# A change to a kernel

A Trainium2 kernel in raw Bass. Each change is traced through the code before it is run; then its result is given, and at the end why.

## The inputs

From the reference program:

~~~python
D_MODEL = 1024
BATCH = 1
SEQ = 512
DEPTH = 2
CHUNK = 64
REC_CHUNK = 16
Q_BLOCK = 128
N_MEM = 256
EPS = 1e-6
MASK_VALUE = -1e30
LB_FLOOR = 1e-30
MLA_HEADS = 4
MLA_Q_LORA = 256
MLA_KV_LORA = 256
MLA_NOPE = 128
MLA_ROPE = 64
MLA_V = 128
MLA_QK = MLA_NOPE + MLA_ROPE
ROPE_THETA = 10000.0
GLA_HEADS = 4
GLA_DK = 32
GLA_DV = 64
GLA_GATE_RANK = 16
GLA_TAU = 16.0
HGRN_HEADS = 4
HGRN_DK = 64
HGRN_DV = 64
D_MIX = MLA_HEADS * MLA_V + GLA_HEADS * GLA_DV + HGRN_HEADS * HGRN_DV
IN_SIZES = (
    MLA_Q_LORA, MLA_KV_LORA, MLA_ROPE,
    GLA_HEADS * GLA_DK, GLA_HEADS * GLA_DK, GLA_HEADS * GLA_DV,
    GLA_GATE_RANK, GLA_HEADS * GLA_DV,
    HGRN_HEADS * HGRN_DK, HGRN_HEADS * HGRN_DK,
    HGRN_HEADS * HGRN_DV, HGRN_HEADS * HGRN_DV,
)
P_IN = sum(IN_SIZES)
CA_HEADS = 4
CA_HEAD_DIM = 128
D_FF = 2816
CONV_WIDTH = 3
kernel_name = 'hybrid_mla_gla_hgrn2_memory_convglu'
~~~

The reference program's inputs, by name, type and shape:

~~~text
x: float32 [1, 512, 1024]
mem: float32 [1, 256, 1024]
positions: int32 [1, 512]
norm_mix: float32 [2, 1024]
w_in: float32 [2, 1024, 2384]
mla_q_lat_norm: float32 [2, 256]
w_q_up: float32 [2, 256, 768]
mla_kv_lat_norm: float32 [2, 256]
w_kv_up: float32 [2, 256, 1024]
mla_q_norm: float32 [2, 192]
mla_k_norm: float32 [2, 192]
gla_w_gate: float32 [2, 16, 128]
gla_b_gate: float32 [2, 128]
gla_out_norm: float32 [2, 64]
hgrn_lb_logits: float32 [2, 256]
hgrn_out_norm: float32 [2, 64]
w_mix_out: float32 [2, 1024, 1024]
norm_ca: float32 [2, 1024]
norm_mem: float32 [2, 1024]
w_ca_q: float32 [2, 1024, 512]
w_ca_kv: float32 [2, 1024, 1024]
ca_q_norm: float32 [2, 128]
ca_k_norm: float32 [2, 128]
w_ca_out: float32 [2, 512, 1024]
norm_ffn: float32 [2, 1024]
w_ffn_in: float32 [2, 1024, 5632]
ffn_conv_w: float32 [2, 3, 2816]
ffn_conv_b: float32 [2, 2816]
w_ffn_out: float32 [2, 2816, 1024]
~~~

## The kernel

This version passes the check below. Parts that the changes do not touch are left out, as marked.

~~~python
def build_trunk(nc, A, out):
    import concourse.bass as bass
    from concourse import mybir
    from contextlib import ExitStack
    import math
    import numpy as np
    f32, f32r, bf16 = mybir.dt.float32, mybir.dt.float32r, mybir.dt.bfloat16
    i32, u8 = mybir.dt.int32, mybir.dt.uint8
    ACT, ALU, AX = mybir.ActivationFunctionType, mybir.AluOpType, mybir.AxisListType
    P = 128
    DEPTH, D, P_IN = A["w_in"].shape
    SEQ = A["x"].shape[1]
    NM = A["mem"].shape[1]
    NT, KD, MT = SEQ // P, D // P, NM // P
    QL, KVL = A["w_q_up"].shape[1], A["w_kv_up"].shape[1]
    NH = 4
    NOPE = VD = P
    QK = A["w_q_up"].shape[2] // NH
    ROPE = QK - NOPE
# ... lines 20 to 30 left out
    C_BQ = C_ROPE + ROPE
# ... lines 32 to 40 left out
    ROPE_LR = ROPE + RANK
# ... lines 42 to 63 left out
    def rope_lr_parts(l, dst):
        d = dst[:, 0:KD * ROPE_LR].rearrange("p (k c) -> p k c", k=KD)
        for c0, c, n in ((0, C_ROPE, ROPE), (ROPE, C_LR, RANK)):
# ... lines 67 to 107 left out
    def half_of(name, w, nk_all, half, k0=0):
# ... lines 109 to 111 left out
    for half in range(2):
        half_of("mix", A["w_mix_out"], KD, half)
    def ckv_parts(half, n):
        def parts(l, dst):
            for k in range(2):
                r0 = (2 * n + k) * P
                src = A["w_ca_kv"][l, r0:r0 + P, :].rearrange("p (h two x) -> p h two x", two=2, x=P)[:, :, half, :]
# ... lines 119 to 127 left out
    for half in range(2):
# ... lines 129 to 133 left out
        for half in range(2):
# ... lines 135 to 137 left out
    with ExitStack() as ctx:
# ... lines 139 to 151 left out
        cos, sin = sb("cos", [P, NT, ROPE // 2]), sb("sin", [P, NT, ROPE // 2])
# ... lines 153 to 174 left out
        kr_rot, kr_tok = place("kr_rot", R6, [P, NT, ROPE]), place("kr_tok", R6 + 1, [P, NT, ROPE])
        rot_tab, r_diag = place("rot_tab", R6 + 8, [P, 8, NT, ROPE // 2]), place("r_diag", R6 + 12, [P, NT, P])
# ... lines 177 to 188 left out
        kT_r, kT_l = place("kT_r", R3, [P, NH, SEQ], f32r), place("kT_l", R3 + 8, [P, 2, SEQ], f32r)
# ... lines 190 to 233 left out
        ang = place("ang", R4 + 4, [P, NT, ROPE // 2])
        turns_i = place("turns_i", R4 + 5, [P, NT, ROPE // 2], i32)
        turns = place("turns", R4 + 6, [P, NT, ROPE // 2])
        over = place("over", R4 + 7, [P, NT, ROPE // 2])
        freq = place("freq", R4 + 8, [P, ROPE // 2])
        pairs = place("pairs", R4 + 9, [P, len(LEVELS), P // 2])
        pb = [ctx.enter_context(nc.psum_tensor(f"bank{i}", [P, 512], f32)) for i in range(8)]
        names = """lo_split hi_split slab_used spread_in mem_in rows_t gains_ready chain_v chain_a chain_p
            hT_mm h_in h_sq_done h_sq_sum r_cols_mm hk_mm hk_evac x_hi_done x_lo_done r_done r_diag_done r_mm r_bc_done
            lat_mm lat_evac lat_sq_done lat_sq_sum lat_hi_done lat_lo_done lat_ss_mm r_lat_done
            rope_mm rope_lr_done rope_t rope_evac q_mm q_evac k_mm k_evac v_mm v_evac qk_ss qk_r qk_done qkT_mm qkT_evac qkT_lo
# ... lines 245 to 251 left out
        S = {n: ctx.enter_context(nc.semaphore(n)) for n in names}
# ... lines 253 to 293 left out
        def odd_blocks(a, m):
            return a.rearrange("p f (b two m) -> p f b two m", two=2, m=m)[:, :, :, 1, :]
        PER_LAYER = dict(
            lo_split=NS, hi_split=NS, spread_in=16 * (1 + len(spread_of)), mem_in=16 * MT, zeroed=5, pair_prod=1, lat_sq_sum=2, tab_done=8,
            qk_prod=1, scores_base=2 * NT, decays_done=len(BLOCKS), k_level=2 * len(BLOCKS), h_sq_done=3 * KD, h_sq_sum=3, r_cols_mm=2, rope_mm=1, lat_mm=4,
            r_mm=2, feat_mm=len(FEATS), lat_ss_mm=1, rope_t=1, q_mm=2 * NT, k_mm=NT, v_mm=NT, tok_mm=2 * NT, qkT_mm=4 * NT,
# ... lines 300 to 302 left out
            k_evac=NT, v_evac=NT, qk_r=2 * NT, tok_evac=2 * NT, f_sig=1, q_silu=1, qkT_evac=4 * NT, gate_exp=1, gate_done=1,
# ... lines 304 to 306 left out
            lat_lo_done=4, feat_evac=len(FEATS), qkT_lo=2 * NT, qk_ss=2 * NT, qk_done=2 * NT, kr_done=1, q_scaled=1, gate_min=1, score_max=20,
# ... lines 308 to 310 left out
        def past(layer, name):
            return layer * PER_LAYER[name]
        with nc.Block() as block:
            arrivals, total = [], [0] * RAW
            @block.sync
            def _(sp):
# ... lines 317 to 331 left out
                for layer in range(DEPTH):
                    for i, (nk, cols, src) in enumerate(slabs):
                        gi = layer * NS + i
                        if i == slab_at["q_up", 0]:
                            sp.dma_start(w_gate[ROPE:ROPE_LR, :], A["gla_w_gate"][layer]).then_inc(S["spread_in"], 16)
# ... lines 337 to 355 left out
                for half in range(2):
                    for t in range(NT):
                        sp.wait_ge(S["h_added"], DEPTH * PER_LAYER["h_added"] - NT * (2 - half) + t + 1)
                        c = slice(half * HALF, (half + 1) * HALF)
                        sp.dma_start(out[0, t * P:(t + 1) * P, c], h_tok[:, t, c]).then_inc(stored, 16)
                sp.wait_ge(stored, 16 * 2 * NT)
            def block_decays(pool, layer):
                pool.wait_ge(S["qkT_mm"], past(layer, "qkT_mm") + 4 * NT)
                pool.wait_ge(S["gate_done"], past(layer, "gate_done") + 1)
                for li, m in enumerate(BLOCKS):
                    d = block_decay(m, slice(0, P), slice(0, 3)).rearrange("p f (b two) -> p f b two", two=2)
                    pool.tensor_tensor(block_decay(2 * m, slice(0, P), slice(0, 3)), d[:, :, :, 0], d[:, :, :, 1], ALU.mult
                                       ).then_inc(S["decays_done"], 1)
                    pool.wait_ge(S["decays_done"], past(layer, "decays_done") + li + 1)
            def pair_products(pool, layer):
                pool.wait_ge(S["q_level"], past(layer, "q_level") + 2)
                pool.wait_ge(S["diag_mm"], past(layer, "diag_mm") + 1)
                pairs_of_ = [a[:, :, :].rearrange("p f (b two) -> p f b two", two=2) for a in (qk, Q, K, decay)]
# ... lines 374 to 376 left out
                for f in (slice(0, 1), slice(1, 3)):
                    pool.tensor_tensor(even[2][:, f], even[2][:, f], odd[3][:, f], ALU.mult).then_inc(S["k_level"], 1)
            def score_base(pool, x):
                v = small[:, DIAG:DIAG + 16 * NT].rearrange("p (two n e) -> p n e two", two=2, n=NT)
                for n in range(NT):
                    pool.tensor_tensor((scores_g, scores_h)[x][:, n].rearrange("p h (c two) -> p h c two", two=2),
                                       pair_eye[:, :].rearrange("p (c two) -> p c two", two=2).unsqueeze(1).to_broadcast([P, NH, P // 2, 2]),
# ... lines 384 to 392 left out
            def recurrences(pool, layer):
# ... lines 394 to 398 left out
                for li, m in enumerate(LEVELS):
                    for x, f in enumerate((slice(0, 1), slice(1, 3))):
                        pool.wait_ge(S["sweep_mm"], past(layer, "sweep_mm") + 4 * li + 2 * (x + 1))
                        d = block_decay(m, slice(0, P), f).rearrange("p f (b two) -> p f b two", two=2)[:, :, :, 1:2]
                        k = K[:, f, :].rearrange("p f (b two m) -> p f b two m", two=2, m=m)[:, :, :, 0, :]
# ... lines 404 to 412 left out
            def _(pool):
# ... lines 414 to 418 left out
                eyes = [a[:, :].rearrange("p (c two) -> p c two", two=2) for a in (pair_eye, ident)]
# ... lines 420 to 438 left out
                for layer in range(DEPTH):
                    for i, (nk, cols, _) in enumerate(slabs):
# ... lines 441 to 446 left out
                        if i == slab_at["kv_up", 1]:
                            pool.wait_ge(S["spread_in"], past(layer, "spread_in") + 16 * (1 + len(spread_of)))
                            pool.wait_ge(S["tables_done"], 2)
                            for z, name in enumerate(("mla_q_norm", "mla_k_norm")):
                                g1, g2 = (spread_col(name)[:, x:x + ROPE // 2].unsqueeze(1).to_broadcast([P, NT, ROPE // 2])
                                          for x in (NOPE, NOPE + ROPE // 2))
# ... lines 453 to 460 left out
                        if i == slab_at["cig", 0]:
                            pool.wait_ge(S["qkT_mm"], past(layer, "qkT_mm") + 4 * NT)
# ... lines 463 to 474 left out
            def _(pe):
# ... lines 476 to 484 left out
                for layer in range(DEPTH):
# ... lines 486 to 577 left out
                    def token_group(names, b0, cols, x, k0, ready, done, evac, nt=NT, before={}, x2=None, k2=None, opened=False, turned=False):
                        nk_all = sum(slabs[slab_at[n]][0] for n in names)
                        k = 0
                        for i, n in enumerate(names):
# ... lines 582 to 584 left out
                            for kk in range(slabs[slab_at[n]][0]):
# ... lines 586 to 588 left out
                                for t in range(nt):
                                    if k == 0 and not opened:
                                        claim(b0 + t)
                                    c = slice(t * P, (t + 1) * P)
# ... lines 593 to 671 left out
                    for t in range(NT):
                        mm = pe.transpose(pb[6][:, t * ROPE:(t + 1) * ROPE], rope_lr[0:ROPE, t * P:(t + 1) * P], ident[0:ROPE, 0:ROPE])
# ... lines 674 to 681 left out
                    for n in range(1, len(FEATS)):
                        feature_chunk(("feat", n), n % 4, 0, S["feat_mm"], (S["feat_evac"], past(layer, "feat_evac") + n + 1))
                        if n == 2:
                            claim(7)
                            pe.wait_ge(S["spread_in"], past(layer, "spread_in") + 16 * (1 + len(spread_of)))
                            mark(pe.matmul(pb[7][:, :], w_gate[ROPE:ROPE_LR, :], rope_lr[ROPE:ROPE_LR, :], start=True, stop=True), S["gate_mm"])
                            freed[7] = (S["gate_min"], past(layer, "gate_min") + 1)
                    def transpose_qk(z, ts):
                        src = (q_tok, k_tok)[z]
                        for t in ts:
                            pe.wait_ge(S["qk_done"], past(layer, "qk_done") + z * NT + t + 1)
                            b = 2 * (t % 2)
                            claim(b)
                            for hd in range(NH):
                                mm = pe.transpose(pb[b][:, hd * P:(hd + 1) * P], src[:, t, PAIR * (hd // 2) + P * (hd % 2):][:, 0:P], ident[:, :])
                            mark(mm, S["qkT_mm"])
                            freed[b] = (S["qkT_evac"], past(layer, "qkT_evac") + 2 * (z * NT + t) + 1)
                            claim(b + 1)
                            for r in range(2):
                                mm = pe.transpose(pb[b + 1][:, r * P:(r + 1) * P], src[:, t, PAIR * r + 2 * NOPE:PAIR * (r + 1)], ident[:, :])
                            mark(mm, S["qkT_mm"])
                            freed[b + 1] = (S["qkT_lo"], past(layer, "qkT_lo") + z * NT + t + 1)
                    def tok_unit(name, group, k, ts, after=lambda p: None):
                        wh, wl = use((name, k // 2))
                        for t in ts:
                            if k == 0:
                                claim(4 + t)
                            mm = product(pb[4 + t][:, 0:TOK_COLS], (x_hi[:, k, t * P:(t + 1) * P], x_lo[:, k, t * P:(t + 1) * P]),
                                         (wh[:, k % 2, :], wl[:, k % 2, :]), k == 0, k == KD - 1, lambda p: after(3 * (t - ts[0]) + p))
                            if k == KD - 1:
                                last = mark(mm, S["tok_mm"])
                                freed[4 + t] = (S["tok_evac"], past(layer, "tok_evac") + group * NT + t + 1)
                        if k % 2 and ts[-1] == NT - 1:
                            released[layer * NS + slab_at[name, k // 2]] = \
                                last if k == KD - 1 else mark(mm, S["cig_half" if (name, k) == ("cig", 3) else "slab_used"])
                    for k in range(KD):
                        tok_unit("bvr", 0, k, range(NT))
                        if k in (1, 3):
                            transpose_qk(0, (k - 1, k))
                        if k in (5, 6):
                            transpose_qk(1, (2 * k - 10, 2 * k - 9))
                    def diagonals(pair, p):
                        if p == 0:
                            claim(3)
                            if pair:
                                pe.wait_ge(S["pair_prod"], past(layer, "pair_prod") + 1)
                            else:
                                pe.wait_ge(S["qk_prod"], past(layer, "qk_prod") + 1)
                        for j in (2 * p, 2 * p + 1):
                            n, f = j // 3, j % 3
                            c, hs = (8 * n, slice(0, NH)) if f == 0 else (8 * n + NH + 2 * (f - 1), slice(NH, NH + 2))
                            mm = pe.matmul(pb[3][:, c:c + hs.stop - hs.start], qk[:, f, n * P:(n + 1) * P], head_of[:, hs],
                                           start=True, stop=True)
                        if p == 5:
                            mark(mm, S["diag_mm"])
                            freed[3] = (S["diag_evac"], past(layer, "diag_evac") + pair + 1)
                    def dense_between(i):
                        first = sum(CIG_UNITS.get(j, 0) for j in range(i))
                        for u in range(first, first + CIG_UNITS.get(i, 0)):
                            ts = (2 * (u % 2), 2 * (u % 2) + 1)
                            if i in (3, 7):
                                tok_unit("cig", 1, u // 2, ts, lambda p: diagonals(i == 7, p))
                            else:
                                tok_unit("cig", 1, u // 2, ts)
                    pe.wait_ge(S["qkT_evac"], past(layer, "qkT_evac") + 4 * NT)
                    pe.wait_ge(S["qkT_lo"], past(layer, "qkT_lo") + 2 * NT)
                    pe.wait_ge(S["v_evac"], past(layer, "v_evac") + NT)
                    def mla_score(o, hd, t, n):
                        pe.matmul(o, qT_n[:, hd, t * P:(t + 1) * P], kT_n[:, hd, 0:n], start=True, stop=False)
                        pe.matmul(o, qT_r[:, hd, t * P:(t + 1) * P], kT_r[:, hd, 0:n], start=False, stop=False)
                        rows_ = slice(ROPE * (hd % 2), ROPE * (hd % 2 + 1))
                        return pe.matmul(o, qT_r[rows_, hd, t * P:(t + 1) * P], kT_l[rows_, hd // 2, 0:n], start=False, stop=True)
                    attend(0, MLA_BANKS, MLA_GROUPS, mla_score, lambda t: (t + 1) * P, lambda n: n * P,
                           lambda n, hd: v_tok[:, n, hd * VD:(hd + 1) * VD], [probsT], probs, between=dense_between)
                    mixed = [0]
                    def mix_units(where):
                        for u in range(mixed[0], mixed[0] + MIX_UNITS[where]):
                            k, c = u // NT, u % NT
                            wh, wl = use(("mix", 0, k // 2))
                            if k == 0:
                                claim(4 + c)
                            if c == 0:
                                pe.wait_ge(S["pv_lo"], past(layer, "pv_lo") + k + 1)
                            mm = product(pb[4 + c][:, :], (wh[:, k % 2, c * P:(c + 1) * P], wl[:, k % 2, c * P:(c + 1) * P]),
                                         (ya_hi[:, k, :], ya_lo[:, k, :]), k == 0, False)
                            if k % 2 and c == NT - 1:
                                released[layer * NS + slab_at["mix", 0, k // 2]] = mark(mm, S["slab_used"])
                        mixed[0] += MIX_UNITS[where]
                    for li, m in enumerate(LEVELS):
                        for x in range(2):
                            pe.wait_ge(S["qx_done"], past(layer, "qx_done") + 2 * li + x + 1)
                            pe.wait_ge(S["k_level"], past(layer, "k_level") + 2 * li + x + 1)
                            for n in range(NT):
                                b = 2 * x + n // 2
                                if n % 2 == 0:
                                    claim(b)
                                bank = pb[b][:, (n % 2) * 256:(n % 2 + 1) * 256].rearrange("p (h c m) -> p h c m", h=NH, m=m)
                                q = Qx[x][li % 2][:, :, n * P:(n + 1) * P].rearrange("p h (c two m) -> p h c two m", two=2, m=m)
                                parts = [(2 * m * c, m, slice(c, c + 1)) for c in range(P // (2 * m))] if m >= 32 else \
                                    [(0, P, slice(0, P // (2 * m)))]
                                for j, nj, cs in parts:
                                    for f in range(1 + x):
                                        hs = slice(0, NH) if x == 0 else slice(2 * f, 2 * f + 2)
                                        mm = pe.matmul(bank[j:j + nj, hs, cs, :], K[:, x + f, n * P + j:n * P + j + nj],
                                                       q[:, hs, cs, 1, :], start=True, stop=True)
                                if n % 2:
                                    mark(mm, S["sweep_mm"])
                                    freed[b] = (S["swept"], past(layer, "swept") + 4 * li + b + 1)
                        mix_units("sweep")
                    pe.wait_ge(S["k_level"], past(layer, "k_level") + 2 * len(BLOCKS))
                    for f in range(3):
                        claim(f)
                        for n in range(NT):
                            mm = pe.transpose(pb[f][:, n * P:(n + 1) * P], K[:, f, n * P:(n + 1) * P], ident[:, :])
                        mark(mm, S["khat_t"])
                        freed[f] = (S["khat_evac"], past(layer, "khat_evac") + f + 1)
                    mix_units("k_hat")
                    pe.wait_ge(S["tok_evac"], past(layer, "tok_evac") + 2 * NT)
                    for n in range(NT - 1):
                        b = U_BANKS[n]
                        claim(b)
                        pe.wait_ge(S["khat_evac"], past(layer, "khat_evac") + 3)
                        pe.matmul(pb[b][:, 0:256], k_hat[:, 0, n, :], bv_tok[:, n, 0:256], start=True, stop=True)
                        for f in range(2):
                            mm = pe.matmul(pb[b][:, 256 + f * P:256 + (f + 1) * P], k_hat[:, 1 + f, n, :],
                                           ci_tok[:, n, f * P:(f + 1) * P], start=True, stop=True)
                        mark(mm, S["u_mm"])
                        freed[b] = (S["state_done"], past(layer, "state_done") + n + 1)
                    for n in range(NT):
# ... lines 811 to 816 left out
                        if n:
                            pe.wait_ge(S["state_done"], past(layer, "state_done") + n)
                            for f in range(3):
                                c = slice(0, 256) if f == 0 else slice(P + f * P, 2 * P + f * P)
# ... lines 821 to 917 left out
            def _(act_):
# ... lines 919 to 928 left out
                def gains_in(r0, r1, n):
                    act_.wait_ge(S["rows_t"], n)
                    act_.activation(gains_all[:, :, r0:r1], pb[6][:, 0:DEPTH * P].rearrange("p (l r) -> p l r", l=DEPTH)[:, :, 0:r1 - r0],
                                    ACT.Copy).then_inc(S["gains_ready"], 1)
# ... lines 933 to 935 left out
                for layer in range(DEPTH):
                    def split_through(i):
                        while nsplit[0] <= min(i, DEPTH * NS - 1):
# ... lines 939 to 943 left out
                            act_.activation(w_hi[k % SPLIT][:, 0:n], raw[k % RAW][:, 0:n], ACT.Copy).then_inc(S["hi_split"], 1)
# ... lines 945 to 951 left out
                    def norm(w, name, ks):
                        for k in ks:
                            act_.wait_ge(S["h_added"], past(layer, "h_added") + (w - 1 if w < 3 else 3) * H_ADDS + k + 1)
                            act_.activation(x_hi[:, k, :], h[:, k, :], ACT.Copy,
# ... lines 956 to 964 left out
                    def attend(base, banks, groups, n_keys, scale, pT, pr, y, turns_first, between):
# ... lines 966 to 980 left out
                        def turned(j):
# ... lines 982 to 985 left out
                            for t in groups[j % n_groups]:
                                nb = n_keys(t) // P
                                ev = act_.activation(pT[hd % len(pT)][:, 0:nb, t * P:(t + 1) * P],
                                                     pb[turn_banks[j % len(turn_banks)]][:, c:c + nb * P].rearrange("p (n q) -> p n q", n=nb), ACT.Copy)
                                c += nb * P
                            ev.then_inc(S["probsT_evac"], 1)
                        for i in range(items + pv_after(base)):
# ... lines 993 to 999 left out
                            if 0 <= j < items and j % n_groups == n_groups - 1:
                                hd = j // n_groups
                                act_.wait_ge(S["pv_mm"], past(layer, "pv_mm") + base // MLA_ITEMS * NH + hd + 1)
                                act_.activation(y[:, hd, :], pb[pv_banks[hd % len(pv_banks)]][:, :], ACT.Copy).then_inc(S["pv_hi"], 1)
                            between(i)
                    def expand(li, x, hd):
                        f, r0, dk = (0, GDK * hd, GDK) if x == 0 else (1 + hd // 2, HDK * (hd % 2), HDK)
                        r = slice(r0, r0 + dk)
                        dst, src = (odd_blocks(a, LEVELS[li]) for a in (Qx[x][li % 2][r, hd:hd + 1, :], Q[r, f:f + 1, :]))
                        ex = act_.activation(dst, src, ACT.Copy)
                        if hd == NH - 1:
                            ex.then_inc(S["qx_done"], 1)
                    if layer == 0:
                        split_through(0)
                        for k in range(KD):
                            act_.wait_ge(S["hT_mm"], k + 1)
                            act_.activation(x_hi[:, k, :], pb[k][:, :], ACT.Copy, scale=gain_of(0, "norm_mix", k)).then_inc(S["x_hi_done"], 1)
                        split_through(1)
                        for k in range(1, KD):
                            act_.wait_ge(S["x_lo_done"], k + 1)
                            act_.activation(h[:, k, :], pb[k][:, :], ACT.Copy).then_inc(S["h_in"], 1)
# ... lines 1021 to 1027 left out
                        act_.activation(h[:, 0, :], pb[7][:, :], ACT.Copy).then_inc(S["h_in"], 1)
# ... lines 1029 to 1039 left out
                    for n in range(4):
# ... lines 1041 to 1044 left out
                        act_.activation(lat_hi[:, n, :], lat[:, n, :], ACT.Copy, scale=g_).then_inc(S["lat_hi_done"], 1)
                    ahead(("feat", 0))
                    act_.wait_ge(S["lat_ss_mm"], past(layer, "lat_ss_mm") + 1)
                    inverse_rms(small[:, R_LAT + 8:R_LAT + 16], small[:, R_LAT:R_LAT + 8], pb[1][:, 0:8], QL, S["r_lat_done"])
                    act_.wait_ge(S["rope_t"], past(layer, "rope_t") + 1)
                    act_.activation(kr_tok[:, :, :], pb[6][:, 0:NT * ROPE].rearrange("p (t c) -> p t c", t=NT), ACT.Copy
                                    ).then_inc(S["rope_evac"], 1)
                    act_.wait_ge(S["r_lat_done"], past(layer, "r_lat_done") + 1)
                    for n in range(2):
                        ahead(("q_up", n))
                        for t in range(NT):
                            act_.wait_ge(S["q_mm"], past(layer, "q_mm") + NT * n + t + 1)
                            act_.activation(q_tok[:, t, n * 2 * QK:(n + 1) * 2 * QK], pb[4 * n + t][:, 0:2 * QK], ACT.Copy,
                                            scale=small[:, R_LAT + 8 + t:R_LAT + 9 + t]).then_inc(S["q_evac"], 1)
                    act_.wait_ge(S["lat_ss_mm"], past(layer, "lat_ss_mm") + 1)
                    for t in range(NT):
                        act_.wait_ge(S["q_evac"], past(layer, "q_evac") + NT + t + 1)
                        act_.activation(q_sq[:, t, :], q_tok[:, t, :], ACT.Square).then_inc(S["sq_done"], 1)
                    ahead(("kv_up", 0))
                    for t in range(NT):
                        act_.wait_ge(S["k_mm"], past(layer, "k_mm") + t + 1)
                        act_.activation(nope_of(k_tok, t), pb[t][:, :].rearrange("p (r h x) -> p r h x", r=2, h=2), ACT.Copy,
                                        scale=small[:, R_LAT + 12 + t:R_LAT + 13 + t]).then_inc(S["k_evac"], 1)
                    ahead(("kv_up", 1))
                    for t in range(NT):
                        act_.wait_ge(S["v_mm"], past(layer, "v_mm") + t + 1)
                        act_.activation(v_tok[:, t, :], pb[4 + t][:, :], ACT.Copy,
                                        scale=small[:, R_LAT + 12 + t:R_LAT + 13 + t]).then_inc(S["v_evac"], 1)
                    for t in range(NT):
                        act_.wait_ge(S["k_evac"], past(layer, "k_evac") + t + 1)
                        act_.activation(k_sq[:, t, :].rearrange("p (r h x) -> p r h x", r=2, h=2), nope_of(k_tok, t), ACT.Square
                                        ).then_inc(S["sq_done"], 1)
                    def r_mix(t):
                        return small[:, R_MIX + 8 + t:R_MIX + 9 + t]
                    ahead(("feat", 1))
                    for t in range(NT):
                        c = R_QK + 4 * t
                        act_.wait_ge(S["qk_ss"], past(layer, "qk_ss") + t + 1)
                        link(act_.activation(small[:, c + 96:c + 100], small[:, c + 64:c + 68], ACT.Ln, bias=eps_c[:, 2:3]))
                        act_.activation(small[:, c + 128:c + 132], small[:, c + 96:c + 100], ACT.Exp, scale=-0.5).then_inc(S["qk_r"], 1)
                    for t in range(NT):
                        ahead(("feat", t + 2))
                        if t == 2:
                            act_.wait_ge(S["gate_mm"], past(layer, "gate_mm") + 1)
                            link(act_.activation(gate_tmp[:, :], pb[7][:, :], ACT.Abs, bias=gain_of(layer, "gla_b_gate", 0)))
                            link(act_.activation(gate_tmp[:, :], gate_tmp[:, :], ACT.Exp, scale=-1.0))
                            act_.activation(gate_tmp[:, :], gate_tmp[:, :], ACT.Ln, bias=ones[:, 0:1]).then_inc(S["gate_exp"], 1)
                        c = R_QK + 4 * (NT + t)
                        act_.wait_ge(S["qk_ss"], past(layer, "qk_ss") + NT + t + 1)
                        inverse_rms(small[:, c + 128:c + 132], small[:, c + 96:c + 100], small[:, c + 64:c + 68], QK, S["qk_r"])
                    ahead(("bvr", 0))
                    act_.wait_ge(S["gate_min"], past(layer, "gate_min") + 1)
                    act_.activation(decay[:, 0, :], decay[:, 0, :], ACT.Exp, scale=1.0 / TAU).then_inc(S["gate_done"], 1)
                    def qkT(z, ts):
                        dn, dr = ((qT_n, qT_r), (kT_n, kT_r))[z]
                        halves = slice(0, ROPE), slice(ROPE, 2 * ROPE)
                        for t in ts:
                            b = 2 * (t % 2)
                            act_.wait_ge(S["qkT_mm"], past(layer, "qkT_mm") + 2 * (z * NT + t) + 1)
                            act_.activation(dn[:, :, t * P:(t + 1) * P], pb[b][:, :].rearrange("p (h q) -> p h q", h=NH),
                                            ACT.Copy, scale=gain_of(layer, "mla_qk_nope", 0) if z else 1.0).then_inc(S["qkT_evac"], 1)
# ... lines 1106 to 1113 stand in the diff
                    ahead(("bvr", 1))
                    act_.wait_ge(S["feat_evac"], past(layer, "feat_evac") + 2)
                    link(act_.activation(K[:, 1:3, :], decay[:, 1:3, :], ACT.Sigmoid, scale=-1.0))
                    act_.activation(decay[:, 1:3, :], decay[:, 1:3, :], ACT.Sigmoid).then_inc(S["f_sig"], 1)
                    act_.wait_ge(S["feat_evac"], past(layer, "feat_evac") + 4)
                    act_.activation(Q[:, 1:3, :], Q[:, 1:3, :], ACT.Silu).then_inc(S["q_silu"], 1)
                    qkT(0, (2, 3))
                    ahead(("bvr", 2))
                    act_.wait_ge(S["nope_done"], 1)
                    qkT(1, (0, 1))
                    ahead(("bvr", 3))
                    qkT(1, (2, 3))
                    for t in range(NT):
                        act_.wait_ge(S["tok_mm"], past(layer, "tok_mm") + t + 1)
                        act_.activation(bv_tok[:, t, :], pb[4 + t][:, 0:256], ACT.Copy, scale=r_mix(t))
                        act_.activation(sg_tok[:, t, 0:256], pb[4 + t][:, 256:512], ACT.Silu, scale=r_mix(t)).then_inc(S["tok_evac"], 1)
                    act_.preload_act_table_set(LOG_EXP)
                    ahead(("cig", 0))
                    def attention_between(i):
                        if i in (3, 7):
                            pair = i == 7
                            act_.wait_ge(S["diag_mm"], past(layer, "diag_mm") + pair + 1)
                            c = DIAG + 8 * NT * pair
                            act_.activation(small[:, c:c + 8 * NT], pb[3][:, 0:8 * NT], ACT.Copy).then_inc(S["diag_evac"], 1)
                        if i == 2:
                            ahead(("cig", 1))
                        if i == 7:
                            ahead(("cig", 2))
                        if i == 11:
                            ahead(("cig", 3))
                        if i == EXPANDS:
                            act_.wait_ge(S["zeroed"], past(layer, "zeroed") + 2)
                            act_.wait_ge(S["q_level"], past(layer, "q_level") + 4)
                        if EXPANDS <= i < EXPANDS + NH:
                            for e in (2 * (i - EXPANDS), 2 * (i - EXPANDS) + 1):
                                expand(0, e // NH, e % NH)
                    attend(0, MLA_BANKS, MLA_GROUPS, lambda t: (t + 1) * P,
                           lambda hd, t: small[:, R_QK + 128 + 4 * t + hd:R_QK + 129 + 4 * t + hd],
                           [probsT], probs, ya_hi, True, attention_between)
                    for t in range(NT):
                        act_.wait_ge(S["tok_mm"], past(layer, "tok_mm") + NT + t + 1)
                        act_.activation(ci_tok[:, t, :], pb[4 + t][:, 0:256], ACT.Copy, scale=r_mix(t))
                        act_.activation(sg_tok[:, t, 256:512], pb[4 + t][:, 256:512], ACT.Copy, scale=r_mix(t)).then_inc(S["tok_evac"], 1)
                    for li, m in enumerate(LEVELS):
                        for x in range(2):
                            if li + 1 < len(LEVELS):
                                act_.wait_ge(S["q_level"], past(layer, "q_level") + 4 + 2 * li + x + 1)
                                if li == 0:
                                    act_.wait_ge(S["zeroed"], past(layer, "zeroed") + 4 + x)
                                else:
                                    act_.wait_ge(S["sweep_mm"], past(layer, "sweep_mm") + 4 * (li - 1) + 2 * (x + 1))
                                for hd in range(NH):
                                    expand(li + 1, x, hd)
                        if li == 1:
                            ahead(("mix", 0, 0))
                    act_.wait_ge(S["tok_evac"], past(layer, "tok_evac") + 2 * NT)
                    act_.activation(sg_tok[:, :, 256:512], sg_tok[:, :, 256:512], ACT.Silu).then_inc(S["sg_done"], 1)
                    act_.preload_act_table_set(LOG_EXP)
                    for f in range(3):
                        act_.wait_ge(S["khat_t"], past(layer, "khat_t") + f + 1)
                        act_.activation(k_hat[:, f], pb[f][:, :].rearrange("p (n q) -> p n q", n=NT), ACT.Copy).then_inc(S["khat_evac"], 1)
# ... lines 1175 to 1185 left out
                    for c in range(4):
                        act_.wait_ge(S["yT_mm"], past(layer, "yT_mm") + c + 1)
                        act_.activation(yb_hi[:, c, :], pb[c][:, :], ACT.Copy).then_inc(S["yT_hi"], 1)
# ... lines 1189 to 1196 left out
                    for k in range(KD):
                        act_.wait_ge(S["memT_mm"], past(layer, "memT_mm") + k // 2 + 1)
                        act_.activation(m_hi[:, k, :], pb[4 + k // 2][:, (k % 2) * NM:(k % 2 + 1) * NM], ACT.Copy,
# ... lines 1200 to 1203 left out
                    def memory_half(half):
                        for m in range(MT):
                            act_.wait_ge(S["ckv_mm"], past(layer, "ckv_mm") + MT * half + m + 1)
                            act_.activation(ckv_tok[:, m, half * HALF:(half + 1) * HALF], pb[4 - 4 * half + m][:, :], ACT.Copy,
# ... lines 1208 to 1216 left out
                    for t in range(NT):
                        act_.wait_ge(S["cq_mm"], past(layer, "cq_mm") + t + 1)
                        act_.activation(cq_tok[:, t, :], pb[t][:, :], ACT.Copy,
                                        scale=small[:, R_CA + 8 + t:R_CA + 9 + t]).then_inc(S["cq_evac"], 1)
                    ahead(("ckv", 1, 0))
                    for r in range(2):
                        act_.wait_ge(S["ckT_mm"], past(layer, "ckT_mm") + r + 1)
                        act_.activation(ckT[:, 2 * r:2 * r + 2, :], pb[2 + r][:, :].rearrange("p (h q) -> p h q", h=2), ACT.Copy,
                                        scale=gain_of(layer, "ca_k_norm", 0)).then_inc(S["ckT_evac"], 1)
                    ahead(("ckv", 1, 1))
                    for t in range(NT):
                        act_.wait_ge(S["cqT_mm"], past(layer, "cqT_mm") + t + 1)
                        act_.activation(cqT[:, :, t * P:(t + 1) * P], pb[4 + t][:, :].rearrange("p (h q) -> p h q", h=NH),
                                        ACT.Copy, scale=gain_of(layer, "ca_q_norm", 0)).then_inc(S["cqT_evac"], 1)
# ... lines 1231 to 1247 left out
                    for g in range(FG):
                        for c in range(FCG):
# ... lines 1250 to 1256 left out
                            if layer == DEPTH - 1 and n in (2, 4):
                                for i in range(2 * (n - 2), 2 * n):
                                    act_.wait_ge(S["hk_mm"], i + 1)
                                    act_.activation(h_tok[:, i // 2, i % 2 * HALF:(i % 2 + 1) * HALF], pb[4 + i % 4][:, :], ACT.Copy
# ... lines 1261 to 1264 left out
                            act_.activation(a_hi[:, c, :], act[n % 2][:, :], ACT.Copy).then_inc(S["a_hi_done"], 1)
# ... lines 1266 to 1275 left out
            def _(dve):
                link = chain(dve, S["chain_v"])
                link(dve.memset(ones[:, :], 1.0))
                inv = (np.float32(THETA) ** (-np.arange(0, ROPE, 2, dtype=np.float32) / np.float32(ROPE))).astype(np.float32)
                for j in range(ROPE // 2 - 1):
                    dve.memset(freq[:, j:j + 1], float(inv[j]))
                link(dve.memset(freq[:, ROPE // 2 - 1:ROPE // 2], float(inv[-1])))
# ... lines 1283 to 1297 left out
                def angles_reduced():
                    dve.wait_ge(S["pos_in"], 16)
                    link(dve.tensor_copy(pos_f[:, :], pos_i[:, :]))
                    link(dve.tensor_tensor(ang[:, :, :], pos_f[:, :].unsqueeze(2).to_broadcast([P, NT, ROPE // 2]),
                                           freq[:, :].unsqueeze(1).to_broadcast([P, NT, ROPE // 2]), ALU.mult))
# ... lines 1303 to 1320 left out
                for layer in range(DEPTH):
# ... lines 1322 to 1391 left out
                    def add_to_tokens(base):
                        dve.wait_ge(S["hk_evac"], 2 * NT)
                        for half in range(2):
                            for t in range(NT):
                                dve.wait_ge(S["proj_mm"], past(layer, "proj_mm") + base + half * NT + t + 1)
                                c = slice(half * HALF, (half + 1) * HALF)
# ... lines 1398 to 1439 left out
                    R2_ = ROPE // 2
# ... lines 1441 to 1449 left out
                    def query(t):
                        c = R_QK + 4 * t
                        dve.wait_ge(S["sq_done"], past(layer, "sq_done") + t + 1)
                        dve.tensor_reduce(four(c), nope_of(q_sq, t), AX.X, ALU.add)
                        link(dve.tensor_reduce(four(c + 32), rope_of(q_sq, t), AX.X, ALU.add))
                        dve.tensor_tensor(small[:, c + 64:c + 68], small[:, c:c + 4], small[:, c + 32:c + 36], ALU.add
                                          ).then_inc(S["qk_ss"], 1)
                        rope = rope_of(q_tok, t)
                        halves = rope[:, :, :, 0:R2_], rope[:, :, :, R2_:ROPE]
                        dve.wait_ge(S["tab_done"], past(layer, "tab_done") + 4)
                        rot = r_diag[:, :, :].rearrange("p a (r h x) -> p a r h x", r=2, h=2)
                        rotate(*halves, [rot_tab[:, j, t, :].unsqueeze(1).unsqueeze(1).to_broadcast([P, 2, 2, R2_]) for j in range(4)],
                               [rot[:, j] for j in range(4)], halves).then_inc(S["qk_done"], 1)
                        dve.wait_ge(S["qk_done"], past(layer, "qk_done") + t + 1)
                    def shared_rope_key():
                        dve.wait_ge(S["rope_evac"], past(layer, "rope_evac") + 1)
                        dve.wait_ge(S["tab_done"], past(layer, "tab_done") + 8)
                        halves = kr_tok[:, :, 0:R2_], kr_tok[:, :, R2_:ROPE]
                        link(rotate(*halves, [rot_tab[:, 4 + j] for j in range(4)], [r_diag[:, j, :].rearrange("p (t x) -> p t x", t=NT) for j in range(4)],
                                    (kr_rot[:, :, 0:R2_], kr_rot[:, :, R2_:ROPE])))
                        sq = r_diag[:, 0:2, :].rearrange("p a c -> p (a c)").rearrange("p (t x) -> p t x", t=NT)
                        link(dve.tensor_tensor(sq, kr_tok[:, :, :], kr_tok[:, :, :], ALU.mult))
                        dve.tensor_reduce(small[:, R_KR:R_KR + NT], sq, AX.X, ALU.add).then_inc(S["kr_done"], 1)
                        dve.wait_ge(S["kr_done"], past(layer, "kr_done") + 1)
                    def key_squares(t):
                        c = R_QK + 4 * (NT + t)
                        dve.wait_ge(S["sq_done"], past(layer, "sq_done") + NT + t + 1)
                        link(dve.tensor_reduce(small[:, c:c + 4], k_sq[:, t, :].rearrange("p (h x) -> p h x", h=NH), AX.X, ALU.add))
                        dve.tensor_scalar(small[:, c + 64:c + 68], small[:, c:c + 4], small[:, R_KR + t:R_KR + t + 1], None, ALU.add
                                          ).then_inc(S["qk_ss"], 1)
                    def key(t):
                        nope, rope = nope_of(k_tok, t), rope_of(k_tok, t)
                        dve.wait_ge(S["qk_r"], past(layer, "qk_r") + NT + t + 1)
                        factor = four(R_QK + 4 * (NT + t) + 128).unsqueeze(3)
                        dve.tensor_tensor(nope, nope, factor.to_broadcast([P, 2, 2, NOPE]), ALU.mult)
                        dve.tensor_tensor(rope, kr_rot[:, t, :].unsqueeze(1).unsqueeze(1).to_broadcast([P, 2, 2, ROPE]),
                                          factor.to_broadcast([P, 2, 2, ROPE]), ALU.mult).then_inc(S["qk_done"], 1)
                    dests = [decay[:, 1, :], decay[:, 2, :], Q[:, 1, :], Q[:, 2, :], Q[:, 0, :], K[:, 0, :]]
                    def feature(n):
                        dve.wait_ge(S["feat_mm"], past(layer, "feat_mm") + n + 1)
                        dve.scalar_tensor_tensor(dests[n], pb[n % 4][:, :], GDK ** -0.5 if n == 4 else 1.0, r_bc[:, :],
                                                 ALU.mult, ALU.mult).then_inc(S["feat_evac"], 1)
                    feature(0)
                    if layer == 0:
                        dve.wait_ge(S["pairs_made"], len(LEVELS))
                        link(dve.tensor_copy(pair_mask[:, :, :], pairs[:, :, :]))
                    for t in range(NT):
                        query(t)
                    shared_rope_key()
                    for t in range(NT):
                        feature(t + 1)
                        key_squares(t)
                        if t:
                            key(t - 1)
                    dve.wait_ge(S["gate_exp"], past(layer, "gate_exp") + 1)
                    link(dve.tensor_scalar(decay[:, 0, :], pb[7][:, :], gain_of(layer, "gla_b_gate", 0), 0.0, ALU.add, ALU.min))
                    dve.tensor_tensor(decay[:, 0, :], decay[:, 0, :], gate_tmp[:, :], ALU.subtract).then_inc(S["gate_min"], 1)
                    key(NT - 1)
                    feature(len(FEATS) - 1)
# ... lines 1509 to 1517 stand in the diff
                            ev.then_inc(S["qkT_lo"], 1)
                    qkT_low(0, (0, 1))
                    dve.wait_ge(S["f_sig"], past(layer, "f_sig") + 1)
                    for n in range(2):
                        r, fl = lb_rest[:, n:n + 1], lb_floor[:, n:n + 1]
                        dve.tensor_scalar(K[:, 1 + n, :], K[:, 1 + n, :], r, None, ALU.mult)
                        link(dve.tensor_scalar(decay[:, 1 + n, :], decay[:, 1 + n, :], r, fl, ALU.mult, ALU.add))
                        dve.tensor_scalar(decay[:, 1 + n, :], decay[:, 1 + n, :], 1.0, None, ALU.min)
                    dve.wait_ge(S["feat_evac"], past(layer, "feat_evac") + 6)
                    dve.wait_ge(S["q_silu"], past(layer, "q_silu") + 1)
                    dve.tensor_scalar(Q[:, 1:3, :], Q[:, 1:3, :], HDK ** -0.5, None, ALU.mult).then_inc(S["q_scaled"], 1)
                    qkT_low(0, (2, 3))
                    qkT_low(1, range(NT))
                    def next_queries(x, m):
                        f = slice(1, 3) if x else slice(0, 1)
                        if m == 0:
                            ins = dve.tensor_tensor(Q[:, f, :], Q[:, f, :], decay[:, f, :], ALU.mult)
                        else:
                            q = odd_blocks(Q[:, f, :], m)
                            d = block_decay(m, slice(0, P), f).rearrange("p f (b two) -> p f b two", two=2)[:, :, :, 0:1]
                            ins = dve.tensor_tensor(q, q, d.to_broadcast([P, 1 + x, SEQ // (2 * m), m]), ALU.mult)
                        ins.then_inc(S["q_level"], 1)
                    def first_queries(i):
                        if i == 3:
                            dve.wait_ge(S["qk_prod"], past(layer, "qk_prod") + 1)
                            dve.wait_ge(S["gate_done"], past(layer, "gate_done") + 1)
                        if i in (3, 4):
                            next_queries(i - 3, 0)
                        if i == 7:
                            dve.wait_ge(S["pair_prod"], past(layer, "pair_prod") + 1)
                        if i in (7, 8):
                            next_queries(i - 7, 1)
                    attend(0, MLA_BANKS, MLA_GROUPS, lambda t: (t + 1) * P, R_QK + 128, True, probs, ya_hi, ya_lo, first_queries)
                    for li, m in enumerate(LEVELS):
                        dve.wait_ge(S["decays_done"], past(layer, "decays_done") + li + 2)
                        for x in range(2):
                            dve.wait_ge(S["qx_done"], past(layer, "qx_done") + 2 * li + x + 1)
                            next_queries(x, m)
                        mask = pair_mask[:, li, :].rearrange("p (c m) -> p c m", m=m).unsqueeze(1).to_broadcast([P, 2 * NH, P // (2 * m), m])
                        for x, sc in enumerate((scores_g, scores_h)):
                            if li == 0:
                                dve.wait_ge(S["scores_base"], past(layer, "scores_base") + NT * (x + 1))
                            for two in range(2):
                                dve.wait_ge(S["sweep_mm"], past(layer, "sweep_mm") + 4 * li + 2 * x + two + 1)
                                bank = pb[2 * x + two][:, :].rearrange("p (f c m) -> p f c m", f=2 * NH, m=m)
                                pair = sc[:, 2 * two:2 * two + 2].rearrange("p n h q -> p (n h) q")
                                dve.copy_predicated(odd_blocks(pair, m), mask, bank).then_inc(S["swept"], 1)
                    dve.wait_ge(S["zeroed"], past(layer, "zeroed") + 3)
                    for n in range(NT - 1):
                        dve.wait_ge(S["u_mm"], past(layer, "u_mm") + n + 1)
                        for hh in range(2 * NH):
                            f, r0, dk = (0, GDK * hh, GDK) if hh < NH else (1 + (hh - NH) // 2, HDK * (hh % 2), HDK)
                            r, c = slice(r0, r0 + dk), slice(64 * hh, 64 * hh + 64)
                            u = pb[U_BANKS[n]][r, c]
                            if n == 0:
                                st = dve.tensor_copy(state[r, n, c], u)
                            else:
# ... lines 1575 to 1679 left out
~~~

## The check

Each version is built for the chip and then run in the instruction-level simulator with its race detector on. The run must end, and the outputs must be finite and agree with the reference within bounds. A version can fail by a data race, a semaphore race, a deadlock, NaN or inf, wrong values, a read of memory that it has not written, or a refusal by the build. The simulator fills memory that was never written with NaN and refuses most reads of bytes that still belong to an earlier tile.

## Change 1, to the kernel above

~~~diff
--- before.py
+++ after.py
@@ -1106,8 +1106,6 @@
                             act_.wait_ge(S["qkT_mm"], past(layer, "qkT_mm") + 2 * (z * NT + t) + 2)
                             two = pb[b + 1][:, 0:2 * P].rearrange("p (r q) -> p r q", r=2)
                             for r in range(2):
-                                if z:
-                                    act_.activation(dr[halves[1 - r], r::2, t * P:(t + 1) * P], two[halves[r]], ACT.Copy)
                                 ev = act_.activation(dr[halves[r], r::2, t * P:(t + 1) * P], two[halves[r]], ACT.Copy)
                             ev.then_inc(S["qkT_evac"], 1)
                     qkT(0, (0, 1))
@@ -1509,9 +1507,14 @@
                     def qkT_low(z, ts):
                         for t in ts:
                             two = pb[2 * (t % 2) + 1][:, 0:2 * P].rearrange("p (r q) -> p r q", r=2)
+                            halves = slice(0, ROPE), slice(ROPE, 2 * ROPE)
+                            if z:
+                                dve.wait_ge(S["qkT_mm"], past(layer, "qkT_mm") + 2 * (z * NT + t) + 2)
+                                for r in range(2):
+                                    dve.tensor_copy(kT_r[halves[1 - r], r::2, t * P:(t + 1) * P], two[halves[r]])
                             dve.wait_ge(S["qkT_evac"], past(layer, "qkT_evac") + 2 * (z * NT + t) + 2)
                             for r in range(2):
-                                half, other = slice(ROPE * r, ROPE * (r + 1)), slice(ROPE * (1 - r), ROPE * (2 - r))
+                                half, other = halves[r], halves[1 - r]
                                 hi = (qT_r, kT_r)[z][half, r::2, t * P:(t + 1) * P].bitcast(f32)
                                 lo = kT_l[half, :, t * P:(t + 1) * P] if z else qT_r[other, r::2, t * P:(t + 1) * P]
                                 ev = dve.tensor_tensor(lo, two[half], hi, ALU.subtract)
~~~

### Trace

1. The diff, in order.
 - ACT `qkT`: for `z` = 1 it loses the crossed copy `dr[halves[1 - r], r::2, ...] <- two[halves[r]]`. The straight copy and its `qkT_evac` increment stay. The memory is `kT_r` and PSUM banks 1 and 3 (`pb[b + 1]`, `b = 2 * (t % 2)`).
 - DVE `qkT_low`: gains a local `halves`. For `z` = 1 it gains a wait on `qkT_mm` and two `tensor_copy` instructions from `two[halves[r]]` into `kT_r[halves[1 - r], r::2, ...]`, placed before the existing `qkT_evac` wait.
 - `half, other` now come from `halves`: 0:64 and 64:128, the same values as before when ROPE = 64.

2. Is all of `kT_r` still written? For r = 0, ACT writes rows 0:64 of heads 0 and 2, and DVE writes rows 64:128 of the same heads. For r = 1, ACT writes rows 64:128 of heads 1 and 3, and DVE writes rows 0:64. Every head gets both halves, from the same source rows as before. Within each head the writers touch disjoint partitions. The values close.

3. Are the new operands legal? Each copy reads one fp32 PSUM operand of 64 partitions by 2 by 128 and writes 4-byte `f32r` in SBUF. VectorE may read PSUM, and there is only one tensor input. A shift from partitions 0:64 to 64:128 already occurs in the subtract for `z` = 0, whose `lo` is `qT_r[other, ...]`. The new form has no second SBUF input, so the quadrant rule for two SBUF inputs does not arise.

4. Do the semaphore counts hold? Per layer, with NT = 4, `transpose_qk` marks `qkT_mm` twice per (z, t). For z = 1, t = 0 the target is 2*4 + 2 = 10; t = 1 gives 12, t = 2 gives 14, t = 3 gives 16, which equals `4 * NT`. ACT still increments `qkT_evac` twice per t, so the later DVE wait is also 10, 12, 14, 16. `qkT_lo` is unchanged. The DVE wait needs only PE, whose claim on bank 1 for t = 2 needs `qkT_lo` from t = 0, already issued by DVE. No cycle is formed.

5. Does PE read the crossed half of `kT_r` too early? `mla_score` follows `pe.wait_ge(S["qkT_lo"], ... + 2 * NT)`. The new copies precede the `qkT_lo` subtract on the strict FIFO DVE queue, and that subtract follows another wait. PE's next use of bank 1 or 3 is held by `freed[b + 1] = (S["qkT_lo"], ...)`, after both copies. The MLA consumers close.

6. Does the DVE write bypass an ordering of the `R3` storage? ACT passed `act_.wait_ge(S["nope_done"], 1)` before `qkT(1, (0, 1))`, and DVE formerly inherited it through `qkT_evac` = 10. Now DVE reaches `kT_r` after `qkT_evac` = 8 from z = 0 and `qkT_mm` = 10. What else occupies `R3`, and where `nope_done` is raised, is in omitted lines, so no fault is drawn from it.

7. Can ACT and DVE be in one PSUM bank at once? For z = 1, t = 0, ACT does:
 `act_.wait_ge(S["qkT_mm"], ... + 2 * (z * NT + t) + 2)`
 then reads `two[halves[0]]` and `two[halves[1]]` of bank 1. DVE does:
 `dve.wait_ge(S["qkT_mm"], ... + 2 * (z * NT + t) + 2)`
 then reads the same two halves of bank 1. Both streams are released by the same value, 10. ACT's increment of `qkT_evac` comes after its reads, but DVE waits on it only after its copies. Nothing DVE signals before its copies is awaited by ACT ahead of its straight copies at this t.

8. Could ACT's preceding bank-0 copy separate them? It waits for 9 and delays ACT on some schedules, but it is no edge: DVE may itself arrive late after `qkT_low(0, (2, 3))`. At t = 1 the same pair meets in bank 3 at value 12; at t = 2 in bank 1 at 14; at t = 3 in bank 3 at 16. Before the change, DVE's first touch of the bank followed `qkT_evac` at 2*(z*NT+t)+2, so ACT had finished its reads.

9. Are two reads harmless? The Trainium skill's page on PSUM says they are not: ScalarE and VectorE on one bank and 32-partition quadrant at once raise `PSUM_COLLISION`, read against read included, and the readers mostly get wrong data. Both engines cover rows 0:64 and 64:128, hence the same quadrants and even the same bytes. The printed code elsewhere keeps such reads apart: DVE reads `pb[7]` only after `gate_exp`, and ACT copies `pb[k]` to `h` only after `x_lo_done`.

10. Weighing: coverage, counts, bank release and operand rules close. The open fault is the unordered ACT and DVE access to banks 1 and 3 for all four key tiles, in both layers. It needs no unusual path, since one increment releases both engines. The forecast is a race reported as a PSUM bank conflict, before any output comparison. The remaining doubt is whether the detector counts read against read.

Verdict before the run: it fails with a data race (chance of passing: 23 in 100).

### Result

The version failed with a data race.

~~~text
PsumBankConflict: PSUM bank conflict (core 0): Activation READ(bank1) and the earlier DVE READ(bank1) both use PSUM bank 1, partitions 0-31, and nothing orders them: the earlier instruction is DVE instruction #168 and engine Activation is only synchronized with DVE instructions through #165.
Prior Instruction I-12061 : DVE TensorCopy wait:S[qkT_mm]>=10 out=[dt.float32r@kT_r_72_set+131072:[[2048, 64], [1024, 2], [1, 128]]] in=[dt.float32@bank1_set:[[512, 64], [1, 256]]] 
Current Instruction I-9928 : ACT Activation wait:S[qkT_mm]>=10 out=[dt.float32r@kT_r_72_set:[[2048, 64], [1024, 2], [1, 128]]] in=[dt.float32@bank1_set:[[512, 64], [1, 256]], 0, 1, 0] func=ActivationFunctionType.Copy 
~~~

## Trying a fix

Step 7 found this: DVE #168, the crossed `tensor_copy`, and ACT's straight copy both wait on `qkT_mm` >= 10 and read bank 1, partitions 0-31; ACT knows DVE only through #165. Placing both copies behind the existing `qkT_evac` wait orders all four key tiles.

~~~diff
--- before.py
+++ after.py
@@ -1509,9 +1509,8 @@
                             two = pb[2 * (t % 2) + 1][:, 0:2 * P].rearrange("p (r q) -> p r q", r=2)
                             halves = slice(0, ROPE), slice(ROPE, 2 * ROPE)
+                            dve.wait_ge(S["qkT_evac"], past(layer, "qkT_evac") + 2 * (z * NT + t) + 2)
                             if z:
-                                dve.wait_ge(S["qkT_mm"], past(layer, "qkT_mm") + 2 * (z * NT + t) + 2)
                                 for r in range(2):
                                     dve.tensor_copy(kT_r[halves[1 - r], r::2, t * P:(t + 1) * P], two[halves[r]])
-                            dve.wait_ge(S["qkT_evac"], past(layer, "qkT_evac") + 2 * (z * NT + t) + 2)
                             for r in range(2):
                                 half, other = halves[r], halves[1 - r]
~~~

`qkT_evac` at 10, 12, 14 and 16 follows ACT's reads, so DVE enters each bank after ACT leaves. `qkT_lo` still follows both copies and holds PE's reuse and `mla_score`. The wait also carries ACT's `nope_done` to DVE. No count changes, and the `qkT_mm` wait is implied. The remaining risk is the copy's rounding to `f32r` on DVE or an ordering of `R3` in left-out lines; a pass is very likely. Chance of passing: 94 in 100.

The patched version passed the check.

The run confirms that the patched order passes the whole check; the patched version was not run on a chip. The patch cures the fault: DVE's key copies now start after ACT has finished reading the tile's bank. The crossed copy stays on DVE, as the change intended. What is given up includes the overlap of that copy with ACT's straight copy of the same tile, which was the conflict itself.

## Why change 1 failed

The rule is in the message and in the Trainium skill's PSUM page: two engines in one bank and 32-partition quadrant at once collide, ScalarE-read with VectorE-read included. In the kernel before the change, ACT made the crossed copy itself, and DVE's first touch of the bank followed the `qkT_evac` wait. When the two reads overlap, a chip would raise `PSUM_COLLISION` and mostly return wrong data to the readers; that overlap on a chip is not run.

The trace in hindsight. The forecast was right. Step 7 decided it by setting the two `qkT_mm` waits side by side; step 9 supplied the read-against-read rule. The last sentence of step 7 is false as written: ACT does await counts that DVE raises before its copies, such as `feat_evac`. Such counts put ACT behind earlier DVE work only; they do not order the two reads of the bank. What is missing is a count raised by one engine after its reads and awaited by the other before its own, so the conclusion of step 7 stands. The words "needs only PE" in step 4 leave out ACT: PE's claim on bank 0 for t = 2 waits for the `qkT_evac` that ACT raises after its bank-0 copy at t = 0. That copy does not wait for DVE's key copies, so this adds no cycle. The result settles the doubt of step 10: the detector does count a read against a read. The failing run shows the pair at bank 1 for the first key tile; it does not show the later tiles or the second layer. Step 6 rested on left-out lines about `nope_done` and drew no fault; in the patched version DVE's key copies follow `qkT_evac` at 10, which ACT raises after its `nope_done` wait.

To carry over. When a PSUM access moves from one engine to another while the first still uses that bank and quadrant, check that the two accesses are ordered, whichever goes first: one must follow the other's completion, directly or through another engine. A matmul's count that releases both does not order them. Two unordered reads of one bank and quadrant by ScalarE and VectorE already conflict.
